# A change to a kernel

A Trainium2 kernel in raw Bass. Each change is traced through the code before it is run; then its result is given, and at the end why.

## The inputs

From the reference program:

~~~python
D_MODEL = 1024
BATCH = 1
SEQ = 512
DEPTH = 1
DEC_BATCH = 8
DEC_SEQ = 4
PAST_LEN = 2048
PAGE_SIZE = 128
HEAD_DIM = 64
N_HEADS_A = 12
N_HEADS_B = 4
N_HEADS = N_HEADS_A + N_HEADS_B
WIDTH_A = N_HEADS_A * HEAD_DIM
WIDTH_B = N_HEADS_B * HEAD_DIM
DIL_PATTERNS = ((128, 1), (512, 4), (2048, 16))
MAX_WINDOW = 2048
BAND_BLOCK = 128
N_IDX_HEADS = 8
IDX_DIM = 64
TOPK_MAX = 256
Q_BLOCK = 128
N_BUCKETS = 32
REL_MAX_DIST = 2048
D_FF = 2816
D_PLE = 256
PROJ_SIZES = (WIDTH_A, WIDTH_A, WIDTH_A, WIDTH_B, HEAD_DIM, HEAD_DIM, N_IDX_HEADS * IDX_DIM, IDX_DIM, N_IDX_HEADS)
D_PROJ = sum(PROJ_SIZES)
B_ROW = 2 * HEAD_DIM + IDX_DIM
ALPHA = (2 * DEPTH) ** 0.25
BETA = (8 * DEPTH) ** -0.25
LN_EPS = 1e-5
kernel_name = "hymba_dilated_dsa_macaron_decoder_step"
_row_gather = jax.vmap(lambda a, i: a[i])
_drawn_inputs = setup_inputs
def setup_inputs(seed: int = 0) -> dict:
    key = jax.random.key(seed)
    ks = jax.random.split(key, 24)
    n_pages = PAST_LEN // PAGE_SIZE
    n_used = DEC_BATCH * n_pages
    n_pool = n_used + max(1, n_used // 4)
    w_buf = min(MAX_WINDOW, PAST_LEN)
    nrm = lambda k, shape, scale: jax.random.normal(k, shape, jnp.float32) * scale
    page_table = jax.random.permutation(ks[6], n_pool)[:n_used].reshape(DEC_BATCH, n_pages).astype(jnp.int32)
    return {
        "x_prompt": nrm(ks[0], (BATCH, SEQ, D_MODEL), 1.0),
        "x_sample": nrm(ks[1], (DEC_BATCH, DEC_SEQ, D_MODEL), 1.0),
        "cache_a_kv": nrm(ks[2], (DEPTH, DEC_BATCH, w_buf, 2, N_HEADS_A, HEAD_DIM), 1.0),
        "cache_b": nrm(ks[3], (DEPTH, n_pool, PAGE_SIZE, B_ROW), 1.0),
        "page_table": page_table,
        "p_prompt": nrm(ks[4], (DEPTH, BATCH, SEQ, D_PLE), 1.0),
        "p_sample": nrm(ks[5], (DEPTH, DEC_BATCH, DEC_SEQ, D_PLE), 1.0),
        "ln_g": 1.0 + nrm(ks[7], (DEPTH, 3, D_MODEL), 0.02),
        "ln_b": nrm(ks[8], (DEPTH, 3, D_MODEL), 0.02),
        "ffn1_wi": nrm(ks[9], (DEPTH, D_MODEL, 2 * D_FF), D_MODEL ** -0.5),
        "ffn1_wo": nrm(ks[10], (DEPTH, D_FF, D_MODEL), BETA * D_FF ** -0.5),
        "w_in": nrm(ks[11], (DEPTH, D_MODEL, D_PROJ), D_MODEL ** -0.5),
        "kidx_ln_g": 1.0 + nrm(ks[12], (DEPTH, IDX_DIM), 0.02),
        "kidx_ln_b": nrm(ks[13], (DEPTH, IDX_DIM), 0.02),
        "w_out": nrm(ks[14], (DEPTH, D_MODEL, D_MODEL), BETA * D_MODEL ** -0.5),
        "ffn2_wi": nrm(ks[15], (DEPTH, D_MODEL, 2 * D_FF), D_MODEL ** -0.5),
        "ffn2_wo": nrm(ks[16], (DEPTH, D_FF, D_MODEL), BETA * D_FF ** -0.5),
        "ple_proj": nrm(ks[17], (DEPTH, D_PLE, D_MODEL), D_PLE ** -0.5),
        "ple_gate": nrm(ks[18], (DEPTH, D_MODEL, D_MODEL), D_MODEL ** -0.5),
        "rel_bias": nrm(ks[19], (N_BUCKETS, N_HEADS), 0.5),
    }
def setup_inputs(seed=0):
    import zlib
    import numpy as np
    out = dict(_drawn_inputs(seed))
    spreads = {}
    factors = {}
    for name, (base, spread) in spreads.items():
        noise = np.random.default_rng([zlib.crc32(name.encode()), seed]).standard_normal(out[name].shape)
        drawn = base * np.exp(spread * noise) if base else spread * noise
        out[name] = __import__('jax').numpy.asarray(drawn.astype(out[name].dtype))
    for name, factor in factors.items():
        out[name] = (out[name] * factor).astype(out[name].dtype)
    return out
~~~

## The kernel

This version passes the check below. Parts that the changes do not touch are left out, as marked.

~~~python
from contextlib import ExitStack
from math import log
import concourse.bass as bass
import numpy as np
from concourse import mybir
F32 = mybir.dt.float32
F32R = mybir.dt.float32r
I32 = mybir.dt.int32
ACT = mybir.ActivationFunctionType
ALU = mybir.AluOpType
AX = mybir.AxisListType
D_MODEL, SEQ, DEC_BATCH, DEC_SEQ, PAST, PAGE = 1024, 512, 8, 4, 2048, 128
HD, HEADS_A, HEADS_B, IDX_HEADS = 64, 12, 4, 8
D_FF, D_PLE, BUCKETS, REL_MAX = 2816, 256, 32, 2048
# ... lines 15 to 24 left out
NDEC = DEC_BATCH * DEC_SEQ
T = SEQ + NDEC
HALF = T // 2
HALVES = ((0, HALF), (HALF, T))
KD = D_MODEL // 128
KF = D_FF // 128
KP = D_PLE // 128
UNIT_TILES = KF // 2
# ... lines 33 to 35 left out
KEY_BLOCKS_A, BLK_NEW = 7, 23
KEYS_A = 128 * KEY_BLOCKS_A
ALL_A = KEYS_A + DEC_BATCH * DEC_SEQ
STRIDED_BLOCKS = 3
STAGES = (("wi1", 44, 8), ("wo1", 16, 11), ("w_in", 26, 8), ("w_out", 8, 8),
          ("wi2", 44, 8), ("wo2", 16, 11), ("gate", 8, 10))
FIRST = {}
# ... lines 43 to 47 left out
STAGE_TILES = {name: tiles for name, _, tiles in STAGES}
# ... lines 49 to 56 left out
def spread(ap, axis, n):
    a = ap.unsqueeze(axis)
    shape = list(a.shape)
    shape[axis] = n
    return a.broadcast_to(shape)
# ... lines 62 to 68 left out
def build_program(nc, x_t, p_t, cache_a, cache_b, page_table, ln, kidx_g, kidx_b, w, rel_bias,
                  rel_rows, consts, onehots, patterns, mask_new, toeplitz, y_t, kv_a_t, a_sample, kv_b_t, ki_b):
    ctx = ExitStack()
    with ctx:
        SBUF_FROM, SBUF_TO = 16512, 229344
        place = {"at": SBUF_FROM}
        def sb(name, shape, dt=F32, at=None):
            size = int(np.prod(shape[1:])) * 4
            if at is None:
                at = place["at"]
                place["at"] += (size + 31) // 32 * 32
                assert place["at"] <= SBUF_TO, (name, place["at"])
            return nc.alloc_sbuf_tensor_at(name, list(shape), dt, offset=at)
# ... lines 82 to 87 left out
        h_at = place["at"]
        HH = sb("hidden_high", [128, KF, T], F32R)
        HL = sb("hidden_rest", [128, KF, T], F32R)
        h_end = y_at = place["at"]
        Y = sb("y", [128, KD, T])
        CP = sb("consts_sb", [128, 352])
        BIAS_A = sb("bias_a", [128, KEYS_A])
        BIAS_N = sb("bias_a_new", [128, 4, NDEC])
        RELB = sb("rel_b", [128, DEC_BATCH, HEADS_B, 4])
        LN = sb("ln_sb", [128, 6, KD])
        KIDX_GB = sb("kidx_gb", [128, 2, HD])
        ONES = sb("ones", [128, 128])
        PAGE_IDS = sb("page_ids", [1, DEC_BATCH * PAGES], I32)
        SMALL = sb("small", [128, 96])
        e_at = place["at"]
        IDENT = CP[:, 0:128]
        MASK_NEW_IX = CP[0:32, 128:160]
        SEL_HEAD = CP[64:72, 160:288]
        SEL_QUERY = CP[0:32, 160:288]
        WMASK = CP[:, 288:352].rearrange("p (k c) -> p k c", k=2)
        SG = sb("silu_gate", [128, 2, T], at=y_at)
        HF = sb("hidden", [128, 2, T], at=y_at + 2 * T * 4)
        P_RAW = sb("p_raw", [128, KP, T], at=y_at + 4 * T * 4)
# ... lines 111 to 123 stand in the diff
        RSTD = sb("rstd", [128, T], at=ln_at + T * 4)
        SQ = sb("squares", [128, KD, T], at=ln_at + 4 * T * 4)
        XN = sb("x_new", [128, 2, T], at=ln_at + 2 * T * 4)
        PROJ = sb("proj", [128, N_PROJ, T], at=h_at)
        vp_at = h_at + N_PROJ * T * 4
        VP = sb("v_prompt", [128, QB_BLOCKS, WIDTH_A], at=vp_at)
        wk_at = vp_at + QB_BLOCKS * WIDTH_A * 4
        TOE = sb("bias_toeplitz", [128, 2, SEQ], at=wk_at)
        PTS = sb("probs_t", [128, 2, SEQ], at=wk_at + 10240)
        MSK = sb("topk_work", [128, 3, SEQ], at=wk_at + 14336)
        TM = sb("bias_masked", [128, 2, SEQ], at=wk_at + 20480)
        KIT = sb("kidx_t", [128, T], at=wk_at + 24576)
        assert wk_at + 24576 + T * 4 <= h_end
        LP = [sb(f"logits{i}", [128, SEQ], at=wk_at + 4096 + 2048 * i if i < 3 else wk_at + 24576) for i in range(4)]
        KI0 = sb("kidx_wi_tok", [128, 5, 72], at=wk_at + 20480)
        KIN = sb("kidx_norm", [128, 5, 128], at=wk_at + 20480 + 1440)
        RL = sb("idx_relu", [128, 2, SEQ], at=wk_at + 10240)
        KIPT = sb("kidx_pages_t", [128, 2, 4, 128], at=wk_at + 4096)
        RLD = sb("idx_relu_dec", [128, 2, 2, 128], at=wk_at + 8192)
        KNEW = sb("k_a_new_tok", [NDEC, WIDTH_A], at=y_at)
        VNEW = sb("v_a_new_tok", [NDEC, WIDTH_A], at=y_at + 3072)
# ... lines 145 to 148 left out
        OH_ = sb("attn_out_high", [128, KD, T], F32R, at=h_at)
        OL_ = sb("attn_out_rest", [128, KD, T], F32R, at=h_at + KD * T * 4)
        SC = sb("idx_scores", [NDEC, PAST + NDEC], at=e_at)
        KB2 = sb("k_b_high_half", [128, T], at=e_at + 8320)
        assert e_at + 10496 <= SBUF_TO and e_at + 5 * T * 4 <= SBUF_TO, SBUF_TO - e_at
# ... lines 154 to 160 left out
        VBN = sb("kv_b_new_tok", [NDEC, 128], at=split_at + 20480)
        assert split_at + 20992 <= h_at
# ... lines 163 to 165 left out
        KNT = sb("k_a_new_t", [128, 6, NDEC], at=raw_at + 10112)
# ... lines 167 to 170 left out
        KVP = sb("kv_b_pages", [128, DEC_BATCH * PAGES, 128], at=h_at)
        STA = sb("logits_a", [128, 4, ALL_A], at=h_at + 65536)
        STB = sb("logits_b", [128, PAST + NDEC], at=h_at + 65536 + 14848)
        OA = sb("out_a", [128, WIDTH_A], at=h_at + 65536 + 23168)
        OB = sb("out_b", [128, 128], at=h_at + 65536 + 26240)
        VN2 = sb("v_a_new", [NDEC, WIDTH_A], at=h_at + 65536 + 26752)
        assert h_at + 65536 + 26752 + 3072 <= h_end
        SM_MINS, SM_MIN, SM_DEN, SM_BMAX, SM_BSUM = 64, 76, 80, 84, 90
        BANK = [ctx.enter_context(nc.psum_tensor(f"bank{i}", [128, 512], F32)) for i in range(8)]
        REV_COPIES = 64
        REV_DRAM = nc.dram_tensor("rev_bias", [16, REV_COPIES, 640], F32, kind="Internal").ap()
        TOE_IN = 16 * (128 // REV_COPIES)
        names = """setup_in ids_in ln_in ones_done relt_done tables_ps tables_out rev_in rev_out
            xh_ready x_ready hi_ready lo_ready unit_used
            silu_done h_done hh_done hl_done y_part y_full sum_done
# ... lines 186 to 189 left out
            topk_prompt_done sc_ps logits_done exp_done den_done probs_done pt_ps pt_sb pv_done o_sb tm_done
            new_rows_out proj_out copy_done
            oh_in vnew_in
            ka_t ka_sb ka_sc ka_logits expa_done
            topk_dec_done kc_ready kc_ready_d kb_t kb_sb kb_sc b_logits b_max b_exp
            pt_ps2 pt_a pt_d vb_all ob_sb oa_sb ob_t va_used va_pair ot_done o_tail
            oh_ready o_ready dve_step""".split()
        S = {n: ctx.enter_context(nc.semaphore(n)) for n in names}
        raw_loaded = [ctx.enter_context(nc.semaphore(f"raw_loaded{i}")) for i in range(RAW_SLOTS)]
        toe_in = [ctx.enter_context(nc.semaphore(f"toe_in{i}")) for i in range(2)]
        ar_in = [ctx.enter_context(nc.semaphore(f"ar_in{i}")) for i in range(4)]
        pg_in = [ctx.enter_context(nc.semaphore(f"pg_in{i}")) for i in range(4)]
        av_in = [ctx.enter_context(nc.semaphore(f"av_in{i}")) for i in range(KEY_BLOCKS_A)]
        kv_in = [ctx.enter_context(nc.semaphore(f"kv_in{i}")) for i in range(8)]
        x_in = [ctx.enter_context(nc.semaphore(f"x_in{i}")) for i in range(2)]
        y_out = [ctx.enter_context(nc.semaphore(f"y_out{i}")) for i in range(2)]
        block = ctx.enter_context(nc.Block())
# ... lines 207 to 212 stand in the diff
            a, b = HALVES[n]
            return t[:, k, a:b]
        TR_FROM, TR_IN_SLOTS, TR_GROUPS = 8, 9, 11
        def tr_bank(g):
            return BANK[5] if g < TR_IN_SLOTS else BANK[4 + 2 * (g - TR_IN_SLOTS)]
        def tr_copies(g):
            bank = tr_bank(g)
            if g < 6:
                return [(VP[:, :, :].rearrange("p a n -> p (a n)")[:, 512 * g:512 * g + 512], bank[:, :])]
            if g == 6:
                return [(KNEW[:, 0:512], bank[0:32, :])]
            if g == 7:
                return [(KNEW[:, 512:768], bank[0:32, 0:256]), (VNEW[:, 0:256], bank[0:32, 256:512])]
            if g == 8:
                return [(VNEW[:, 256:768], bank[0:32, :])]
            if g == 9:
                return [(VBT[:, :, :].rearrange("p a n -> p (a n)"), bank[:, :])]
            return [(VBN[:, 0:HD], bank[0:32, HD:128]), (VBN[:, HD:128], bank[0:32, HD:128])]
# ... lines 231 to 238 left out
        def pt_copies(i):
            which, q, part = pt_group(i)
            bank = BANK[5 + i % 2]
            if which == "b":
                if q == 4:
                    return [(PTB[0:32, 16, :], bank[0:32, 0:128])]
                return [(PTB[:, 4 * q:4 * q + 4, :].rearrange("p g n -> p (g n)"), bank[:, :])]
            if part == 0:
                return [(PTA[:, q % 2, 0:4, :].rearrange("p g n -> p (g n)"), bank[:, :])]
            return [(PTA[:, q % 2, 4:7, :].rearrange("p g n -> p (g n)"), bank[:, 0:384]),
                    (PTA[0:32, q % 2, 7, :], bank[0:32, 384:512])]
# ... lines 250 to 255 left out
        def _(sp):
# ... lines 257 to 261 left out
            def load_unit(name, i, j, free=True):
                u0, n_tiles = FIRST[name], STAGE_TILES[name]
                slot = raw_slot(u0, j)
                if free:
                    sp.wait_ge(S["lo_ready"], u0 + i * 4 + j - 3)
# ... lines 267 to 269 left out
            def load_stage(name, first, iters, copies=0, copy0=0):
                with sp.Fori(first, iters) as i:
                    for j in range(4):
                        load_unit(name, i, j)
                        if j < copies:
                            cache_copy(i * copies + (j + copy0))
            load_unit("wi1", 0, 0, free=False)
            for k in range(0, KD, 4):
                sp.dma_start(Y[:, k:k + 4, :], x_t[:, k:k + 4, :]).then_inc(x_in[k // 4], 16)
            load_unit("wi1", 0, 1, free=False)
            sp.dma_start(RELC[0:32, :], rel_bias).then_inc(S["setup_in"], 16)
            sp.dma_start(RELC[32:34, :], rel_rows).then_inc(S["setup_in"], 16)
            for t in range(4):
                sp.dma_start(RELREP[32 * t:32 * t + 32, :], rel_bias).then_inc(S["setup_in"], 16)
            sp.dma_start(CP[:], consts).then_inc(S["setup_in"], 16)
            sp.dma_start(TP[:], toeplitz).then_inc(S["setup_in"], 16)
            sp.dma_start(OH[:], onehots).then_inc(S["setup_in"], 16)
            sp.dma_start(LNC[:], patterns).then_inc(S["setup_in"], 16)
            sp.dma_start(MNEW[:], mask_new).then_inc(S["setup_in"], 16)
            for j in range(2, 4):
                load_unit("wi1", 0, j, free=False)
            sp.dma_start(LN[:], ln).then_inc(S["ln_in"], 16)
# ... lines 292 to 300 stand in the diff
                    sp.wait_ge(S["ids_in"], 16)
                    sp.wait_ge(S["x_ready"], 2 * KD)
                if g >= 4:
                    sp.wait_ge(S["kp_t"], g - 3)
                for b in range(DEC_BATCH):
                    page = sp.value_load(PAGE_IDS[0:1, b * PAGES + g:b * PAGES + g + 1],
                                         min_val=0, max_val=cache_b.shape[0] - 1)
                    sp.dma_start(PG[:, g % 4, b, :],
                                 cache_b[bass.ds(page, 1), :, 2 * HD:3 * HD].rearrange("o p n -> (o p) n")
                                 ).then_inc(pg_in[g % 4], 16)
            for c in range(N_PROJ):
                load_unit("w_in", c // 4, c % 4)
                if 4 <= c < 8:
                    load_idx_pages(c - 4)
                elif 11 <= c < 7 + PAGES:
                    load_idx_pages(c - 7)
                if c == 3:
# ... lines 318 to 383 left out
            load_stage("wi2", 0, UP_ITERS, copies=2, copy0=39)
            sp.dma_start(P_RAW[:], p_t).then_inc(S["p_in"], 16)
            load_stage("wo2", 0, 4, copies=3, copy0=61)
            load_stage("gate", 0, 2)
# ... lines 388 to 396 left out
        def _(pool):
            def rest(name, i, j):
                u0, tiles = FIRST[name], STAGE_TILES[name]
                slot, s = raw_slot(u0, j), (u0 + j) % 2
                pool.wait_ge(S["hi_ready"], u0 + i * 4 + j + 1)
# ... lines 402 to 404 left out
            def rests(name, first, iters):
                with pool.Fori(first, iters) as i:
# ... lines 407 to 411 left out
            def ln_rest(which, nxt):
                for j in range(2):
                    rest(nxt, 0, j)
                for m in range(1, 4):
# ... lines 416 to 418 left out
                    nc.gpsimd.tensor_tensor(SQ[:, 0, :], SQ[:, 0, :], SQ[:, m, :], ALU.add).then_inc(S["sq_added"], 1)
# ... lines 420 to 426 left out
            rest("wi1", 0, 0)
# ... lines 428 to 430 left out
            for j in range(1, 4):
                rest("wi1", 0, j)
            rests("wi1", 1, UP_ITERS)
# ... lines 434 to 441 left out
            pool.wait_ge(S["rev_out"], 16)
            def load_bias(h):
                for p in range(0, 128, REV_COPIES):
                    rows = bass.AP(REV_DRAM.tensor, 640 * REV_COPIES * h + 127 - p, [[639, REV_COPIES], [1, SEQ]])
                    pool.dma_start(TOE[p:p + REV_COPIES, h % 2, :], rows).then_inc(toe_in[h % 2], 16)
# ... lines 447 to 452 left out
            def mask_bias(h, i):
# ... lines 454 to 462 left out
                nc.gpsimd.tensor_tensor(TM[:, n % 2, 0:nk], TOE[:, h % 2, SEQ - nk:SEQ],
                                        MSK[:, i - 1, 0:nk], ALU.add).then_inc(S["tm_done"], 1)
# ... lines 465 to 497 left out
            rests("wi2", 1, UP_ITERS)
# ... lines 499 to 502 left out
        def _(act):
            def high(u0, i, j, tiles):
                slot, s = raw_slot(u0, j), (u0 + j) % 2
                act.wait_ge(raw_loaded[slot], (i + (u0 + j) // 4) * 16 + 16)
                if not (isinstance(i, int) and u0 + 4 * i + j < 2):
                    act.wait_ge(S["unit_used"], u0 + i * 4 + j - 1)
                nc.scalar.activation(WH[:, s, 0:tiles, :], RAW[:, slot, 0:tiles, :], ACT.Copy
                                     ).then_inc(S["hi_ready"], 1)
            def high_of(u):
                high(u % 4, u // 4, 0, tiles_of(u))
            def up_stage(which):
                name = ("wi1", "wi2")[which]
                u0 = FIRST[name]
                def pair(i, split):
                    for s in range(2):
                        for j in (2 * s + 2, 2 * s + 3):
                            split(i, j)
                        if not (isinstance(i, int) and i == 0 and which == 0):
                            act.wait_ge(S["h_done"], 22 * which + i * 2 + s - 1)
                        act.wait_ge(S["unit_used"], u0 + i * 4 + 2 * s + 1)
                        for n in range(2):
# ... lines 524 to 530 stand in the diff
                act.wait_ge(S["mean_ps"], which + 1)
                for n, (a, b) in enumerate(HALVES):
                    last = nc.scalar.activation(MEAN[:, a:b], BANK[4 + n][:, 0:HALF], ACT.Copy)
                last.then_inc(S["mean_sb"], 1)
                for m in range(KD):
                    act.wait_ge(S["centred"], KD * which + m + 1)
                    nc.scalar.activation(SQ[:, m, :], Y[:, m, :], ACT.Square).then_inc(S["squared"], 1)
                act.wait_ge(S["var_sb"], which + 1)
                nc.scalar.activation(RSTD[:], RSTD[:], ACT.Sqrt).then_inc(S["std_sb"], 1)
                if which == 0:
                    act.wait_ge(S["ln_in"], 48)
                for m in range(KD):
                    act.wait_ge(S["zed"], KD * which + m + 1)
                    g, b = LN[:, 2 * which, m:m + 1], LN[:, 2 * which + 1, m:m + 1]
                    nc.scalar.activation(XH[:, m, :], Y[:, m, :], ACT.Identity, bias=b, scale=g
                                         ).then_inc(S["xh_ln"], 1)
            high_of(0)
            high_of(1)
# ... lines 549 to 553 left out
            def project(c):
                u0 = FIRST["w_in"]
                if c + 2 < N_PROJ:
                    high(u0, (c + 2) // 4, (c + 2) % 4, 8)
                act.wait_ge(S["unit_used"], u0 + c + 1)
                nc.scalar.activation(PROJ[:, c, 0:HALF], BANK[2 * (c % 2)][:, 0:HALF], ACT.Copy,
# ... lines 560 to 566 left out
            def relu_dec(g):
# ... lines 568 to 570 left out
                nk = 128 if g < PAGES else NDEC
# ... lines 572 to 649 left out
            for j in range(5):
                nk = 512 if j < 4 else NDEC
# ... lines 652 to 672 left out
            for m in range(KD):
# ... lines 674 to 678 left out
                    act.wait_ge(S["y_final"], m - 1)
                for n in range(2):
                    last = nc.scalar.activation(half(SG, s, n), BANK[4 * s + n][:, 0:HALF], ACT.Sigmoid)
                last.then_inc(S["gate_sig"], 1)
        @block.vector
        def _(dve):
            own = Steps(dve, S["dve_step"])
            v = nc.vector
            for k in range(KD):
                if k % 4 == 0:
                    dve.wait_ge(x_in[k // 4], 16)
                v.tensor_copy(XH[:, k, :], Y[:, k, :]).then_inc(S["xh_ready"], 1)
            v.memset(RELA[:], 0.0)
            own.done(v.memset(RELB[:], 0.0))
            dve.wait_ge(S["setup_in"], 16 * 11)
            for t in range(4):
                rel = RELREP[32 * t:32 * t + 32, :]
# ... lines 696 to 710 stand in the diff
                        dve.wait_ge(S["silu_done"], done)
                        dve.wait_ge(S["unit_used"], u0 + i * 4 + 2 * s + 2)
                        for n in range(2):
                            last = v.scalar_tensor_tensor(half(HF, s, n), half(SG, s, n), 0.5,
                                                          BANK[4 * s + 2 + n][:, 0:HALF], ALU.mult, ALU.mult)
                        last.then_inc(S["h_done"], 1)
                        dve.wait_ge(S["h_done"], done)
                        v.tensor_copy(HH[:, bass.ds(c, 1), :], HF[:, s:s + 1, :]).then_inc(S["hh_done"], 1)
                        dve.wait_ge(S["hh_done"], done)
# ... lines 720 to 725 stand in the diff
                own.done(v.memset(SUM[:], 0.0))
                with dve.Fori(0, KD // 2) as i:
                    for s in range(2):
                        done = i * 2 + (KD * which + s + 1)
                        m = i * 2 + s
                        dve.wait_ge(S["unit_used"], u0 + i * (2 * per) + per * (s + 1))
                        for n, (a, b) in enumerate(HALVES):
                            last = v.scalar_tensor_tensor(
                                Y[:, bass.ds(m, 1), a:b], XH[:, bass.ds(m, 1), a:b].bitcast(F32), ALPHA,
                                BANK[2 * s + n][:, 0:HALF].unsqueeze(1), ALU.mult, ALU.add)
                        last.then_inc(S["y_part"], 1)
                        dve.wait_ge(S["y_part"], done)
                        v.scalar_tensor_tensor(Y[:, bass.ds(m, 1), :], XL[:, bass.ds(m, 1), :].bitcast(F32), ALPHA,
                                               Y[:, bass.ds(m, 1), :], ALU.mult, ALU.add).then_inc(S["y_full"], 1)
                        dve.wait_ge(S["y_full"], done)
                        v.tensor_tensor(SUM[:].unsqueeze(1), SUM[:].unsqueeze(1), Y[:, bass.ds(m, 1), :], ALU.add
                                        ).then_inc(S["sum_done"], 1)
                        dve.wait_ge(S["sum_done"], done)
            def layer_norm(which):
# ... lines 745 to 748 left out
                for n, (a, b) in enumerate(HALVES):
                    last = v.tensor_scalar_add(RSTD[:, a:b], BANK[6 + n][:, 0:HALF], LN_EPS)
# ... lines 751 to 755 left out
                for m in range(KD + 1):
                    if m < KD:
                        v.tensor_tensor(Y[:, m, :], Y[:, m, :], RSTD[:], ALU.mult).then_inc(S["zed"], 1)
                    if m >= 1:
# ... lines 760 to 764 left out
                        v.tensor_scalar(XN[:, k % 2, :], Y[:, k, :], g, b, ALU.mult, ALU.add).then_inc(S["xn_done"], 1)
            up_stage(0)
            dve.wait_ge(S["rev_out"], 16)
            down_stage(0)
            layer_norm(0)
            def project(c):
                dve.wait_ge(S["unit_used"], FIRST["w_in"] + c + 1)
                v.tensor_scalar_mul(PROJ[:, c, HALF:T], BANK[2 * (c % 2) + 1][:, 0:HALF],
# ... lines 773 to 792 left out
            own.done(v.tensor_tensor(KIN[:, :, 0:HD], KIN[:, :, 0:HD], spread(KIDX_GB[:, 0, :], 1, 5), ALU.mult))
            own.done(v.tensor_tensor(KIN[:, :, 0:HD], KIN[:, :, 0:HD], spread(KIDX_GB[:, 1, :], 1, 5), ALU.add))
# ... lines 795 to 808 left out
            v.tensor_tensor(WB[:], spread(BANK[7][:, 0:32], 1, 2), WMASK, ALU.mult).then_inc(S["wsel_done"], 1)
            def index_sum(n):
# ... lines 811 to 816 left out
                else:
                    dve.wait_ge(S["ix_acc"], n)
                    last = v.scalar_tensor_tensor(MSK[:, i - 1, 0:nk], RL[:, n % 2, 0:nk], weight,
                                                  MSK[:, i - 1, 0:nk], ALU.mult, ALU.add)
                last.then_inc(S["ix_acc"], 1)
            def index_row(g):
# ... lines 823 to 825 left out
                else:
                    last = v.tensor_tensor(SC[:, PAST:PAST + NDEC], BANK[7][0:32, 0:NDEC], MASK_NEW_IX, ALU.add)
# ... lines 828 to 889 left out
            for n in range(N_STEPS):
# ... lines 891 to 902 left out
                v.tensor_tensor_reduce(out=LP[n % 4][:, 0:nk], in0=SCORE_BANK[n % 4][:, 0:nk], in1=bias, scale=-1.0,
                                       scalar=3.0e38, op0=ALU.add, op1=ALU.min,
# ... lines 905 to 920 left out
            for a in range(4):
# ... lines 922 to 928 left out
                for j, (src, bias, c0, c1) in enumerate((
                        (lo_bank[:, :], BIAS_A[:, 0:512], 0, 512),
                        (hi_bank[:, 0:384], BIAS_A[:, 512:KEYS_A], 512, KEYS_A),
                        (hi_bank[:, 384:416], BIAS_N[:, a, :], KEYS_A, ALL_A))):
                    last = v.tensor_tensor_reduce(out=STA[:, a, c0:c1], in0=src, in1=bias, scale=-1.0,
                                                  scalar=3.0e38, op0=ALU.add, op1=ALU.min,
# ... lines 935 to 948 left out
            for j in range(5):
                nk = 512 if j < 4 else NDEC
# ... lines 951 to 957 left out
            own.done(v.tensor_reduce(SMALL[:, SM_BMAX:SM_BMAX + 1], SMALL[:, SM_BSUM:SM_BSUM + 5], AX.X, ALU.add))
# ... lines 959 to 980 left out
            for a in range(4):
# ... lines 982 to 991 left out
                for c in range(6):
                    bank, col = (BANK[7], 128 * c) if c < 4 else (BANK[4], 128 * (c - 4))
                    for h2 in range(2):
                        lo = slice(64 * h2, 64 * h2 + 64)
                        q = 8 * c + 4 * h2
                        last = v.tensor_copy(OT[lo, c, SEQ + 8 * a:SEQ + 8 * a + 8].rearrange("p (b t) -> p b t", t=4),
                                             bank[lo, col:col + 128].rearrange("p (b r) -> p b r", b=2)[:, :, q:q + 4])
# ... lines 999 to 1010 left out
            for m in range(KD):
# ... lines 1012 to 1015 left out
                for n in range(2):
                    last = v.tensor_tensor(half(HF, s, n), half(SG, s, n), BANK[4 * s + 2 + n][:, 0:HALF], ALU.mult)
                own.done(last)
                own.done(v.tensor_tensor(HF[:, s, :], HF[:, s, :], XH[:, m, :].bitcast(F32), ALU.add))
                v.tensor_tensor(HF[:, s, :], HF[:, s, :], XL[:, m, :].bitcast(F32), ALU.add).then_inc(S["y_final"], 1)
        @block.tensor
        def _(pe):
            mm = nc.tensor.matmul
            def tile(banks, s, j, xh, xl, start, stop):
                wh, wl = WH[:, s, j, :], WL[:, s, j, :]
                for n in range(2):
                    mm(banks[n][:, 0:HALF], wh, xh[n], start=start, stop=False)
                for n in range(2):
                    mm(banks[n][:, 0:HALF], wh, xl[n], start=False, stop=False)
                for n in range(2):
                    last = mm(banks[n][:, 0:HALF], wl, xh[n], start=False, stop=stop)
                return last
            def unit(u0, i, j, banks, high, low, k0, count, first, last_tile, ready=None, between=None):
                s = (u0 + j) % 2
                pe.wait_ge(S["lo_ready"], u0 + i * 4 + j + 1)
                for t in range(count):
                    if ready is not None:
                        pe.wait_ge(S["x_ready"], ready + t + 1)
                    k = k0 + t
                    last = tile(banks, s, t, [half(high, k, n) for n in range(2)], [half(low, k, n) for n in range(2)],
                                first and t == 0, last_tile and t == count - 1)
                    if between is not None and t < count - 1:
                        between(t)
                return last
            def up_stage(which):
                u0 = FIRST[("wi1", "wi2")[which]]
                def pair(i, ready=None):
# ... lines 1048 to 1062 stand in the diff
                name, order = ("wo1", "wo2")[which], (0, 2)[which]
                u0 = FIRST[name]
                pe.wait_ge(S["hl_done"], KF * (which + 1) - 1)
                def last_chunk(t):
                    if t == UNIT_TILES - 2:
                        pe.wait_ge(S["hl_done"], KF * (which + 1))
                def pair(i):
                    for s in range(2):
                        if not (isinstance(i, int) and i == 0 and which == 0):
                            pe.wait_ge(S["y_part"], KD * order + i * 2 + s - 1)
                        for part in range(2):
                            unit(u0, i, 2 * s + part, BANK[2 * s:2 * s + 2], HH, HL, UNIT_TILES * part, UNIT_TILES,
                                 part == 0, part == 1,
                                 between=last_chunk if isinstance(i, int) and s == 0 and part == 1 else None
                                 ).then_inc(S["unit_used"], 1)
                pair(0)
                with pe.Fori(1, KD // 2) as i:
                    pair(i)
            def layer_norm(which):
                if which == 0:
                    pe.wait_ge(S["ones_done"], 1)
                pe.wait_ge(S["sum_done"], KD * (which + 1))
                for n, (a, b) in enumerate(HALVES):
                    last = mm(BANK[4 + n][:, 0:HALF], ONES[:], SUM[:, a:b], start=True, stop=True)
                last.then_inc(S["mean_ps"], 1)
                order = [4, 5, 6, 0, 7]
                for m in order:
                    if m == 0:
                        pe.wait_ge(S["sq_added"], 3 * (which + 1))
                    else:
                        pe.wait_ge(S["squared"], KD * which + m + 1)
                    for n in range(2):
                        last = mm(BANK[6 + n][:, 0:HALF], ONES[:], half(SQ, m, n), start=m == order[0], stop=m == order[-1])
# ... lines 1096 to 1109 stand in the diff
            def project(c, ready=None, between=None):
                if c >= 2:
                    pe.wait_ge(S["proj_a"], c - 1)
                    pe.wait_ge(S["proj_d"], c - 1)
                unit(FIRST["w_in"], c // 4, c % 4, BANK[2 * (c % 2):2 * (c % 2) + 2], XH, XL, 0, KD, True, True,
                     ready, between).then_inc(S["unit_used"], 1)
            tr = nc.tensor.transpose
            for c in range(7):
                project(c, ready=KD if c == 0 else None)
            pe.wait_ge(S["proj_a"], C_IDX + 1)
            pe.wait_ge(S["proj_d"], C_IDX + 1)
            for k in range(5):
                n = 128 if k < 4 else NDEC
                last = tr(BANK[4][0:n, 72 * k:72 * k + 72], PROJ[0:72, C_IDX, 128 * k:128 * k + n], IDENT[0:72, 0:72])
            last.then_inc(S["kiw_ps"], 1)
            mm(BANK[7][:, 0:32], SEL_HEAD, PROJ[64:72, C_IDX, SEQ:T], start=True, stop=True).then_inc(S["wsel_ps"], 1)
            for c in range(7, IDX_FROM):
# ... lines 1127 to 1134 left out
            def index_prompt(n):
# ... lines 1136 to 1140 left out
                mm(BANK[5][:, 0:nk], PROJ[lo, C_QI + h // 2, 128 * i:128 * i + 128], KIT[lo, 0:nk],
# ... lines 1142 to 1150 left out
            def index_scores(g):
# ... lines 1152 to 1155 left out
                nk = 128 if g < PAGES else NDEC
                for p in range(4):
                    keys = KIPT[:, g % 2, p, :] if g < PAGES else KIT[:, SEQ:T]
                    last = mm(BANK[6][64 * (p % 2):64 * (p % 2) + 64, 128 * (p // 2):128 * (p // 2) + nk],
                              QIB[:, p, :], keys, start=True, stop=True)
                last.then_inc(S["kp_sc"], 1)
            def index_sum(g):
# ... lines 1163 to 1165 left out
                nk = 128 if g < PAGES else NDEC
                for a in range(2):
                    last = mm(BANK[7][0:32, 0:nk], WB[:, a, :], RLD[:, g % 2, a, 0:nk], start=a == 0, stop=a == 1)
                last.then_inc(S["kp_sum"], 1)
            def token_major(g):
# ... lines 1171 to 1177 left out
                for q in range(4):
# ... lines 1179 to 1181 left out
                    elif g < 9:
                        src, n = PROJ[:, C_KA + 4 * (g - 6) + q, SEQ:T], NDEC
                    elif g == 9:
                        src, n = PROJ[:, C_KV, 128 * q:128 * q + 128], 128
                    elif q == 0:
                        src, n = PROJ[:, C_KV, SEQ:T], NDEC
# ... lines 1188 to 1216 left out
            def scores(n):
# ... lines 1218 to 1227 left out
                mm(SCORE_BANK[n % 4][:, 0:nk], PROJ[lo, C_QA + h // 2, 128 * i:128 * i + 128], keys,
# ... lines 1229 to 1236 left out
            def values(n):
# ... lines 1238 to 1242 left out
                for j in range(i + 1):
                    val = VP[:, j, 64 * h:64 * h + 64] if h < HEADS_A else VBT[:, j, HD:128]
                    last = mm(BANK[4 + q % 2][base:base + 64, 128 * i:128 * i + 128], val,
# ... lines 1246 to 1256 left out
            def key_scores_a(n):
# ... lines 1258 to 1263 left out
                for c in range(6):
                    last = mm(banks[k // 4][rows, 128 * (k % 4):128 * (k % 4) + 128], QBLKA[:, c, 48 * b:48 * b + 64],
                              KTA[:, n % 2, 128 * c:128 * c + 128], start=c == 0, stop=c == 5)
                if k == 6:
                    for c in range(6):
                        last = mm(banks[1][rows, 384:416], QBLKA[:, c, 48 * b:48 * b + 64], KNT[:, c, :],
# ... lines 1270 to 1284 left out
            for j in range(5):
                nk = 512 if j < 4 else NDEC
                if j == 4:
                    pe.wait_ge(S["ka_logits"], 3)
                mm(BANK[j][:, 0:nk], relb, OHB[:].rearrange("p k n -> p (k n)")[:, 512 * j:512 * j + nk],
                   start=True, stop=False, skip_group_check=True)
            mm(BANK[4][:, 0:32], QBLKB[:].rearrange("p a n -> p (a n)"), KB2[:, SEQ:T], start=False, stop=False,
               skip_group_check=True)
            for g in range(PAGES + 1):
# ... lines 1294 to 1304 left out
                if g >= 1:
                    m = g - 1
                    pe.wait_ge(S["kb_sb"], m + 1)
                    for p in range(4):
                        last = mm(BANK[m // 4][32 * p:32 * p + 32, 128 * (m % 4):128 * (m % 4) + 128], QBLKB[:, p, :],
# ... lines 1310 to 1312 left out
            for j in range(5):
                nk = 512 if j < 4 else NDEC
                mm(BANK[j][:, 0:nk], SEL_QUERY, SC[:, 512 * j:512 * j + nk], start=False, stop=True,
                   skip_group_check=True).then_inc(S["b_logits"], 1)
            def pt_transposes(i):
# ... lines 1318 to 1322 left out
                for j in range(4 if which == "a" or q < 4 else 1):
                    k = 4 * (part if which == "a" else q) + j
                    n = 128
                    if which == "a":
                        c0 = 128 * k
                        if k == 7:
                            n = NDEC
                        src = STA[:, q, c0:c0 + n]
                    else:
                        if k == 16:
                            n = NDEC
# ... lines 1334 to 1344 left out
            for g in range(PAGES + 1):
                for p in range(4):
# ... lines 1347 to 1350 left out
                    last = mm(BANK[7][32 * p:32 * p + 32, 0:128], probs, val, start=g == 0, stop=g == PAGES,
# ... lines 1352 to 1354 left out
            def out_transposes_a(a):
                pe.wait_ge(S["oa_sb"], a + 1)
                pe.wait_ge(S["ot_done"], a + 1)
                for c in range(6):
                    bank, col = (BANK[7], 128 * c) if c < 4 else (BANK[4], 128 * (c - 4))
                    last = tr(bank[:, col:col + 128], OA[:, 128 * c:128 * c + 128], IDENT)
                last.then_inc(S["ob_t"], 1)
            for a in range(4):
                if a >= 2:
                    pe.wait_ge(S["oa_sb"], a - 1)
                for b in (2 * a, 2 * a + 1):
                    rows = slice(64 * (b % 2), 64 * (b % 2) + 64)
                    for k in range(8):
                        if k < 7:
                            pe.wait_ge(av_in[k], 16 * (b + 1))
                        for q in range(2):
# ... lines 1371 to 1374 left out
                            last = mm(BANK[2 * (a % 2) + q][rows, 0:384], probs, val, start=k == 0, stop=k == 7)
# ... lines 1376 to 1392 left out
            u0 = FIRST["w_out"]
            pe.wait_ge(S["o_ready"], KD + 1)
            for i in range(2):
                for j in range(4):
                    s = j % 2
                    pe.wait_ge(S["y_part"], KD + i * 4 + j - 1)
                    unit(u0, i, j, BANK[2 * s:2 * s + 2], OH_, OL_, 0, KD, True, True).then_inc(S["unit_used"], 1)
# ... lines 1400 to 1403 left out
            u0 = FIRST["gate"]
            for m in range(KD):
# ... lines 1406 to 1408 left out
                unit(u0, 0, m, BANK[4 * s:4 * s + 2], XH, XL, 0, KD, True, True, KD * 3 if m == 0 else None)
                for t in range(KP):
                    last = tile(BANK[4 * s + 2:4 * s + 4], (u0 + m) % 2, KD + t, [half(PH, t, n) for n in range(2)],
# ... lines 1412 to 1422 left out
def shape_constants():
# ... lines 1424 to 1428 left out
    patterns[:, 0:KEYS_A] = log_count(PAST + t[:, None] - np.concatenate(rows)[None, :])
    patterns[:, KEYS_A:] = (p % 4)[None, :] == t[:, None]
# ... lines 1431 to 1448 left out
    for step in range(4):
        onehots[32 * step + bucket(step - kt), BLK_NEW, np.arange(32)] = 1.0
# ... lines 1451 to 1459 left out
def kernel(x_prompt, x_sample, cache_a_kv, cache_b, page_table, p_prompt, p_sample, ln_g, ln_b,
# ... lines 1461 to 1464 left out
    def features(a, b, chunks):
        both = np.concatenate([np.asarray(a).reshape(SEQ, -1), np.asarray(b).reshape(NDEC, -1)])
# ... lines 1467 to 1470 left out
    def up_units(a):
        u = units(a, KD, 2 * KF)
        return np.ascontiguousarray(u.reshape(2, KF, 128, KD, 128).transpose(1, 0, 2, 3, 4)).reshape(2 * KF, 128, KD, 128)
    wa, wb, wi_ = WIDTH_A, HEADS_B * HD, IDX_HEADS * HD
    w_in0 = np.asarray(w_in)[0]
    at = np.cumsum([0, wa, wa, wa, wb, HD, HD, wi_, HD, IDX_HEADS])
# ... lines 1477 to 1481 left out
    w = {
        "wi1": up_units(np.asarray(ffn1_wi)[0]),
# ... lines 1484 to 1528 left out
~~~

## The check

Each version is built for the chip and then run in the instruction-level simulator with its race detector on. The run must end, and the outputs must be finite and agree with the reference within bounds. A version can fail by a data race, a semaphore race, a deadlock, NaN or inf, wrong values, a read of memory that it has not written, or a refusal by the build. The simulator fills memory that was never written with NaN and refuses most reads of bytes that still belong to an earlier tile.

## Change 1, to the kernel above

~~~diff
--- before.py
+++ after.py
@@ -111,13 +111,15 @@
         SUM = sb("sum_acc", [128, T], at=e_at)
         PH = sb("p_high", [128, KP, T], F32R, at=e_at + T * 4)
         PL = sb("p_rest", [128, KP, T], F32R, at=e_at + 3 * T * 4)
-        OH = sb("onehots_sb", [128, 24, 128], at=h_at)
-        TP = sb("toeplitz_sb", [34, 640], at=h_at + 12288)
-        RELC = sb("rel_sb", [34, 16], at=h_at + 16384)
-        RELREP = sb("rel_rep", [128, 16], at=h_at + 16512)
-        RELA = sb("rel_a", [128, 2, 16, 4], at=h_at + 16640)
-        LNC = sb("patterns_sb", [4, 1024], at=h_at + 20480)
-        MNEW = sb("mask_new_sb", [128, 4, NDEC], at=h_at + 24576)
+        table_at = h_at + (KF + 10) * T * 4
+        assert table_at + 25088 <= h_end
+        OH = sb("onehots_sb", [128, 24, 128], at=table_at)
+        TP = sb("toeplitz_sb", [34, 640], at=table_at + 12288)
+        RELC = sb("rel_sb", [34, 16], at=table_at + 16384)
+        RELREP = sb("rel_rep", [128, 16], at=table_at + 16512)
+        RELA = sb("rel_a", [128, 2, 16, 4], at=table_at + 16640)
+        LNC = sb("patterns_sb", [4, 1024], at=table_at + 20480)
+        MNEW = sb("mask_new_sb", [128, 4, NDEC], at=table_at + 24576)
         REV = sb("rev_sb", [16, 640], at=e_at + 4096)
         ln_at = h_end - (4 + KD) * T * 4
         MEAN = sb("mean", [128, T], at=ln_at)
@@ -207,6 +209,9 @@
         UP_ITERS = KF // 2
         SCORE_BANK = [BANK[0], BANK[1], BANK[6], BANK[7]]
         N_STEPS = 4 * (HEADS_A + HEADS_B)
+        FREE = 512 - HALF
+        TABLE_REV = [(n, FREE * n, min(640, FREE * (n + 1))) for n in range(3)]
+        TABLE_BIAS = [(3 + n, FREE * n, min(KEYS_A, FREE * (n + 1))) for n in range(4)]
         def raw_slot(u0, j):
             return (u0 + j) % RAW_SLOTS
         def half(t, k, n):
@@ -292,9 +297,9 @@
             sp.dma_start(KIDX_GB[:, 0, :], kidx_g.partition_broadcast(128)).then_inc(S["ln_in"], 16)
             sp.dma_start(KIDX_GB[:, 1, :], kidx_b.partition_broadcast(128)).then_inc(S["ln_in"], 16)
             sp.dma_start(PAGE_IDS[:], page_table.rearrange("b g -> (b g)").unsqueeze(0)).then_inc(S["ids_in"], 16)
-            sp.wait_ge(S["rev_in"], 1)
-            sp.dma_start(REV_DRAM, spread(REV[:], 1, REV_COPIES)).then_inc(S["rev_out"], 16)
-            load_stage("wi1", 1, UP_ITERS, copies=2, copy0=-2)
+            load_stage("wi1", 1, 3)
+            load_stage("wi1", 3, 7, copies=3, copy0=-9)
+            load_stage("wi1", 7, UP_ITERS, copies=2, copy0=-2)
             load_stage("wo1", 0, 4, copies=3, copy0=20)
             def load_idx_pages(g):
                 if g == 0:
@@ -524,7 +529,11 @@
                             last = nc.scalar.activation(half(SG, s, n), BANK[4 * s + n][:, 0:HALF], ACT.Silu)
                         last.then_inc(S["silu_done"], 1)
                 pair(0, lambda i, j: high(u0, i, j, 8))
-                with act.Fori(1, UP_ITERS - 1) as i:
+                if which == 0:
+                    pair(1, lambda i, j: high(u0, i, j, 8))
+                    act.wait_ge(S["rev_in"], 1)
+                    nc.scalar.dma_start(REV_DRAM, spread(REV[:], 1, REV_COPIES)).then_inc(S["rev_out"], 16)
+                with act.Fori(2 - which, UP_ITERS - 1) as i:
                     pair(i, lambda i, j: high(u0, i, j, 8))
                 pair(UP_ITERS - 1, lambda i, j: high_of(u0 + 4 * i + j))
             def layer_norm(which):
@@ -696,15 +705,18 @@
                 v.tensor_copy(RELA[32 * t:32 * t + 32, :, 0:HEADS_A, t], spread(rel[:, 0:HEADS_A], 1, 2))
                 last = v.tensor_copy(RELB[32 * t:32 * t + 32, :, :, t], spread(rel[:, HEADS_A:16], 1, DEC_BATCH))
             last.then_inc(S["relt_done"], 1)
-            dve.wait_ge(S["tables_ps"], 1)
-            v.tensor_copy(REV[:, 0:512], BANK[6][0:16, :])
-            v.tensor_copy(REV[:, 512:640], BANK[7][0:16, 0:128]).then_inc(S["rev_in"], 1)
-            v.tensor_copy(BIAS_A[:, 0:512], BANK[4][:, :])
-            v.tensor_copy(BIAS_A[:, 512:KEYS_A], BANK[5][:, 0:KEYS_A - 512])
-            v.tensor_tensor(BIAS_N[:], spread(BANK[5][:, 384:416], 1, 4), MNEW[:], ALU.add).then_inc(S["tables_out"], 1)
+            def keep_tables():
+                dve.wait_ge(S["tables_ps"], 1)
+                for bank, c0, c1 in TABLE_REV:
+                    last = v.tensor_copy(REV[:, c0:c1], BANK[bank][0:16, HALF:HALF + c1 - c0])
+                last.then_inc(S["rev_in"], 1)
+                for bank, c0, c1 in TABLE_BIAS:
+                    v.tensor_copy(BIAS_A[:, c0:c1], BANK[bank][:, HALF:HALF + c1 - c0])
+                v.tensor_tensor(BIAS_N[:], spread(BANK[7][:, HALF:HALF + 32], 1, 4), MNEW[:], ALU.add
+                                ).then_inc(S["tables_out"], 1)
             def up_stage(which):
                 u0 = FIRST[("wi1", "wi2")[which]]
-                with dve.Fori(0, UP_ITERS) as i:
+                def hidden(i):
                     for s in range(2):
                         done = i * 2 + (22 * which + s + 1)
                         c = i * 2 + s
@@ -720,6 +732,11 @@
                         v.tensor_tensor(HL[:, bass.ds(c, 1), :], HF[:, s:s + 1, :],
                                         HH[:, bass.ds(c, 1), :].bitcast(F32), ALU.subtract
                                         ).then_inc(S["hl_done"], 1)
+                if which == 0:
+                    hidden(0)
+                    keep_tables()
+                with dve.Fori(1 - which, UP_ITERS) as i:
+                    hidden(i)
             def down_stage(which):
                 name = ("wo1", "w_out", "wo2")[which]
                 u0, per = FIRST[name], (2, 1, 2)[which]
@@ -1048,15 +1065,13 @@
                     for s in range(2):
                         if not (isinstance(i, int) and i == 0 and which == 0):
                             pe.wait_ge(S["h_done"], 22 * which + i * 2 + s - 1)
-                        if isinstance(i, int) and which == 0 and s == 1:
-                            pe.wait_ge(S["tables_out"], 1)
                         for j in (2 * s, 2 * s + 1):
                             banks = BANK[4 * s + 2 * (j % 2):4 * s + 2 * (j % 2) + 2]
                             unit(u0, i, j, banks, XH, XL, 0, KD, True, True, ready if j == 0 else None
                                  ).then_inc(S["unit_used"], 1)
-                            if isinstance(i, int) and which == 0 and j == 0:
-                                bias_tables()
                 pair(0, ready=KD * 2 * which)
+                if which == 0:
+                    bias_tables()
                 with pe.Fori(1, UP_ITERS) as i:
                     pair(i)
             def down_stage(which):
@@ -1096,14 +1111,16 @@
                 last.then_inc(S["sq_used"], 1)
             def bias_tables():
                 pe.wait_ge(S["setup_in"], 16 * 11)
-                mm(BANK[6][0:16, :], RELC[:], TP[:, 0:512], start=True, stop=True)
-                mm(BANK[7][0:16, 0:128], RELC[:], TP[:, 512:640], start=True, stop=True)
                 pe.wait_ge(S["relt_done"], 1)
+                pe.wait_ge(S["h_done"], 2)
+                for bank, c0, c1 in TABLE_REV:
+                    mm(BANK[bank][0:16, HALF:HALF + c1 - c0], RELC[:], TP[:, c0:c1], start=True, stop=True)
                 rela = RELA[:].rearrange("p b h t -> p (b h t)")
-                for bank, c0, c1 in ((BANK[4], 0, 512), (BANK[5], 512, KEYS_A)):
-                    mm(bank[:, 0:c1 - c0], rela, OH[:].rearrange("p k n -> p (k n)")[:, c0:c1], start=True, stop=False)
-                    mm(bank[:, 0:c1 - c0], LNC[:, KEYS_A:1024], LNC[:, c0:c1], start=False, stop=True)
-                mm(BANK[5][:, 384:416], rela, OH[:, BLK_NEW, 0:32], start=True, stop=True).then_inc(S["tables_ps"], 1)
+                for bank, c0, c1 in TABLE_BIAS:
+                    out = BANK[bank][:, HALF:HALF + c1 - c0]
+                    mm(out, rela, OH[:].rearrange("p k n -> p (k n)")[:, c0:c1], start=True, stop=False)
+                    mm(out, LNC[:, KEYS_A:1024], LNC[:, c0:c1], start=False, stop=True)
+                mm(BANK[7][:, HALF:HALF + 32], rela, OH[:, BLK_NEW, 0:32], start=True, stop=True).then_inc(S["tables_ps"], 1)
             up_stage(0)
             down_stage(0)
             layer_norm(0)
~~~

### Trace

1. The hunks, in order.
- SBUF tables `OH` to `MNEW` move from `h_at` to `table_at = h_at + (KF + 10) * T * 4`.
- `FREE = 240`; `TABLE_REV` uses banks 0-2, `TABLE_BIAS` banks 3-6, in columns from `HALF = 272`.
- SP: the `rev_in` wait and the `REV_DRAM` DMA leave; `load_stage("wi1", ...)` splits into trips 1-2, 3-6, 7-10.
- ACT: `pair(1)` is unrolled for `which == 0`, then it waits on `rev_in` and issues the `REV_DRAM` DMA; the loop starts at `2 - which`.
- DVE: the table copies become `keep_tables()`.
- DVE: `hidden(0)`, then `keep_tables()`, then `Fori(1 - which, UP_ITERS)`.
- PE: the `tables_out` wait is removed; `bias_tables()` moves after `pair(0)`.
- PE: `bias_tables` waits for `h_done >= 2` and writes columns from 272 in banks 0-7.

2. Shapes. `TABLE_REV` is (0, 0, 240), (1, 240, 480), (2, 480, 640). `TABLE_BIAS` is (3, 0, 240), (4, 240, 480), (5, 480, 720), (6, 720, 896). The widest output ends at column 272 + 240 = 512, the end of the bank. Bank 7 takes columns 272:304. Every column that `keep_tables` copies has a matmul with the same slice, and `REV` 0:640 and `BIAS_A` 0:896 are fully covered. Each DVE instruction has one PSUM input. A plain fp32 DMA from the ACT queue is HWDGE and is legal.

3. Do the moved tables collide with `HL`? One chunk is 544 * 4 = 2176 bytes. `table_at` is chunk 32 from `h_at`, which is chunk 10 of `HL`. The tables span 24576 + 512 = 25088 bytes, under the 12 chunks (26112 bytes) left before `h_end`, so the assert holds. DVE writes `HL[:, 10]` in `hidden(5)`. That follows `keep_tables` in the DVE queue and follows `dve.wait_ge(S["tables_ps"], 1)`, so the PE reads of `OH`, `TP`, `RELC`, `RELA` and `LNC` are complete. The DVE read of `MNEW` is followed by the self-waits on `h_done` and `hh_done` in `hidden(1)`. The setup DMAs are covered by `dve.wait_ge(S["setup_in"], 16 * 11)`. `hidden(0)` writes chunks 0 and 1 of `HH` and `HL`, below `table_at`. This is closed.

4. Cache copies. The old indices were `i * 2 + j - 2` for i = 1..10, that is 0..19. The new second stage gives `i * 3 + j - 9`: i = 3 gives 0, 1, 2 and i = 6 gives 9, 10, 11. The third gives i = 7: 12, 13 and i = 10: 18, 19. The set is again 0..19, and `wo1` continues at 20. The body of `cache_copy` is left out.

5. Do the table matmuls hit banks still read from `pair(0)`? `pe.wait_ge(S["h_done"], 2)` means DVE has finished reading banks 2, 3 (s = 0) and 6, 7 (s = 1). Each of those DVE instructions followed `silu_done >= done`, so ACT has finished banks 0, 1, 4, 5. The `start=True` matmuls clear only written-bits, and no accumulation group is open at that point. Closed by that wait.

6. Deadlock on the new path? `h_done >= 2` needs `hidden(0)`, which needs `silu_done` 1, 2 and `unit_used` 2, 4. ACT `pair(0)` splits units 2-5; `high` of unit 5 waits `unit_used >= 4` and a load that waits `lo_ready >= 2`. All of these are met by PE `pair(0)`. `relt_done` is raised before `hidden(0)`. ACT `pair(1)` needs `unit_used` up to 8 and `h_done` up to 2; PE supplies these without `rev_in`. `rev_in` comes from `keep_tables`, which needs only `tables_ps`. SP no longer waits on `rev_in`. `dve.wait_ge(S["rev_out"], 16)` comes after the up stage. No cycle is found.

7. What orders `keep_tables` against PE `pair(1)`? PE raises `tables_ps` on the bank 7 table matmul and goes straight into `pair(1)`. With `FIRST["wi1"]` taken as 0, as `high_of(0)` suggests, the waits for i = 1, s = 0 are `h_done >= 1`, already met, and `lo_ready >= 5`. Unit 4 was split by ACT in `pair(0)`, s = 1, so `lo_ready` reaches 5 without any DVE table work. PE then issues `mm(banks[n][:, 0:HALF], wh, xh[n], ...)` into `BANK[0]` and `BANK[1]`, 128 partitions, 48 matmuls for the unit.

8. At the same signal DVE passes `dve.wait_ge(S["tables_ps"], 1)` and reads `BANK[0][0:16, 272:512]`, then `BANK[1][0:16, 272:512]`. The PE writes are columns 0:272 and the reads are columns 272:512, so the bytes are disjoint. The Trainium skill, page "PSUM — Partial Sum Buffer", states that two engines on the same bank and 32-partition quadrant collide even at different addresses, and that guards must go by bank and quadrant. Partitions 0:16 lie in quadrant 0, which the matmul writes. Is there a wait between them? The old line `pe.wait_ge(S["tables_out"], 1)` is removed, and the PE up stage is printed in full in the diff with no wait on `rev_in` or `tables_out`. Both accesses start from one event with nothing between them, so they are unordered on every schedule.

9. The remaining banks. Unit 5 writes `BANK[2]`, `BANK[3]` after `lo_ready >= 6` only, against DVE reads of bank 2 (`REV`) and bank 3 (`BIAS_A`). For s = 1 PE waits `h_done >= 2`, also met before `keep_tables`, and writes banks 4-7 against the reads of banks 4-6 and `BANK[7][:, 272:304]`. The first wait that implies `keep_tables` has ended is `h_done >= 3` in `pair(2)`. ACT `pair(1)` also reads `BANK[0][:, 0:HALF]` after `h_done >= 1` and `unit_used >= 5`, unordered with the DVE read of bank 0; the same page counts a read against a read by two engines as a collision.

10. Values if the bank conflict were ignored: the up matmuls clear written-bits of the whole bank but not data, and the table groups are finished, so the table columns would hold correct numbers. The fault is the unordered bank sharing, not arithmetic.

11. The `REV` DMA on ACT reads `REV` after `rev_in >= 1`, raised by the last of the three copies on the in-order DVE queue. `SUM` at `e_at` spans 2176 bytes and ends below `REV` at `e_at + 4096`. The readers of `REV_DRAM` wait on `rev_out >= 16`. This is closed.

12. Weighing. Space, shapes, copy indices and semaphore counts close, and no wait cycle appears. The first fault met is the DVE read of `BANK[0]` columns 272:512 in `keep_tables` beside the PE write of `BANK[0]` columns 0:272 in `pair(1)`, unordered on every schedule since the `tables_out` wait is gone. The conflicts on banks 1-7 and the ACT read follow. The columns are disjoint, so a detector tracking only bytes would pass it; the check counts PSUM bank conflicts as races. The forecast is a data race on a PSUM bank.

Verdict before the run: it fails with a data race (chance of passing: 33 in 100).

### Result

The version failed with a data race.

~~~text
PsumBankConflict: PSUM bank conflict (core 0): DVE READ(bank0) and the earlier PE WRITE(bank0) both use PSUM bank 0, partitions 0-31, and nothing orders them: the earlier instruction is PE instruction #221 and engine DVE is only synchronized with PE instructions through #204.
Prior Instruction I-8885 :  PE Matmult out=[dt.float32@bank0_set:[[512, 128], [1, 272]]] in=[dt.float32r@x_high_49_set+1088:[[4352, 128], [1, 272]], dt.float32r@w_rest_53_set+256:[[2816, 128], [1, 128]]] start_tensor_calc=False stop_tensor_calc=False tile_size=(128, 128) tile_position=(0, 0) 
Current Instruction I-6954 : DVE TensorCopy wait:S[tables_ps]>=1 out=[dt.float32@rev_sb_79_set:[[640, 16], [1, 240]]] in=[dt.float32@bank0_set+272:[[512, 16], [1, 240]]] 
~~~

## Trying a fix

Steps 7 to 9 found it: the PE write of bank 0 (#221, `w_rest`) is a `pair(1)` matmul, DVE is synchronized only through #204, and the read is the first `REV` copy. `pair(1)` must wait for `tables_out`; one wait before it covers all eight banks and ACT.

~~~diff
--- before.py
+++ after.py
@@ -1073,4 +1073,5 @@
                 if which == 0:
                     bias_tables()
+                    pe.wait_ge(S["tables_out"], 1)
                 with pe.Fori(1, UP_ITERS) as i:
                     pair(i)
~~~

`tables_out` is raised by the last instruction of `keep_tables`, so every table read on DVE precedes `pair(1)`, and ACT reads those banks only after its `unit_used` signals. No cycle arises: `keep_tables` needs `hidden(0)` and `tables_ps`, both supplied before the new wait. The wait adds no memory or semaphore. The remaining risk is a fault hidden behind this one, such as the moved tables or the resliced copies meeting a left-out line; the printed counts close. Chance of passing: 90 in 100.

The patched version passed the check.

The run confirms that one wait for `tables_out` before `pair(1)` closes the race and brings no deadlock; the patched version was not run on a chip. The wait cures the fault and keeps the tables in the spare columns. It gives up the overlap of `keep_tables` with `pair(1)` on PE, and holds banks 0 and 1 until bank 7 is read too.

## Why change 1 failed

The rule that decides the case comes from the Trainium skill, "PSUM — Partial Sum Buffer": two engines may not use one bank and 32-partition quadrant at once, even at disjoint columns. That page reports error status 1004 and mostly wrong read data when such accesses overlap, so the failing version could go wrong on a chip too (not run). Before the change the tables sat in banks 4-7, which s = 0 leaves alone, and `pe.wait_ge(S["tables_out"], 1)` stood before PE reused them at s = 1.

The trace in hindsight. Step 8 decided it: disjoint columns of one bank and quadrant, with the `tables_out` wait gone. Step 6 names the wrong raiser: `hidden(0)` on DVE, not PE, raises `h_done` to 2; its conclusion stands, because `hidden(0)` precedes `keep_tables()`, and the patched version ran to its end. The same step says that PE `pair(0)` meets all the earlier waits, but it raises only `unit_used`: ACT raises `silu_done`, and the lines that raise `lo_ready` are left out. The result settles the doubt of step 12: the detector tracks bank and quadrant, not bytes alone. The conflicts of step 9 on the other banks and the ACT read of bank 0 were not reported in the failing run; the wait in the patched version orders them as well, and its pass agrees. Step 7 rested on a guess, `FIRST["wi1"]` taken as 0, and on left-out lines that raise `lo_ready`; step 4 rested on the left-out `cache_copy`.

To carry over. When a change packs a second result into the unused columns of a PSUM bank, or removes a wait that guarded a bank's reuse, check that semaphore waits, directly or through a chain, order every two accesses by different engines to that bank and quadrant, a read against a read included. Disjoint columns give no protection.
